# A change to a kernel

A Trainium2 kernel in raw Bass. Each change is traced through the code before it is run; then its result is given, and at the end why.

## The inputs

From the reference program:

~~~python
D_MODEL = 1024
BATCH = 1
SEQ = 512
DEPTH = 1
DEC_BATCH = 8
DEC_SEQ = 4
PAST_LEN = 4096
PAGE_SIZE = 128
D_CONV = D_MODEL
CONV_WIDTH = 31
CONV_BUF = CONV_WIDTH - 1
M_HEADS = 4
D_M = 2 * D_MODEL
DV = D_M // M_HEADS
DK = DV // 2
D_QK = M_HEADS * DK
D_FF = 4 * D_MODEL
CHUNK = 128
EPS = 1e-6
FGATE_BIAS_INIT = 3.0
IN_SIZES = (D_CONV, D_CONV, D_QK, D_QK, D_M, D_M, M_HEADS, M_HEADS, D_MODEL, D_MODEL)
D_IN = sum(IN_SIZES)
kernel_name = "conformer_mlstm_gated_hybrid_step"
_drawn_inputs = setup_inputs
def setup_inputs(seed: int = 0) -> dict:
    key = jax.random.key(seed)
    ks = jax.random.split(key, 32)
    nrm = jax.random.normal
    f32 = jnp.float32
    x_prompt = nrm(ks[0], (BATCH, SEQ, D_MODEL), f32)
    x_sample = nrm(ks[1], (DEC_BATCH, DEC_SEQ, D_MODEL), f32)
    state_conv = nrm(ks[2], (DEPTH, DEC_BATCH, CONV_BUF, D_CONV), f32)
    state_C = 0.1 * nrm(ks[3], (DEPTH, DEC_BATCH, M_HEADS, DV, DK), f32)
    state_n = 0.5 * nrm(ks[4], (DEPTH, DEC_BATCH, M_HEADS, DK), f32)
    state_m = nrm(ks[5], (DEPTH, DEC_BATCH, M_HEADS), f32)
    def gain(k, n):
        return 1.0 + 0.05 * nrm(k, (DEPTH, n), f32)
    f_start = sum(IN_SIZES[:7])
    b_in = 0.02 * nrm(ks[8], (DEPTH, D_IN), f32)
    b_in = b_in.at[:, f_start:f_start + M_HEADS].add(FGATE_BIAS_INIT)
    return {
        "x_prompt": x_prompt,
        "x_sample": x_sample,
        "state_conv": state_conv,
        "state_C": state_C,
        "state_n": state_n,
        "state_m": state_m,
        "g_pre_mix": gain(ks[6], D_MODEL),
        "w_in": nrm(ks[7], (DEPTH, D_MODEL, D_IN), f32) * D_MODEL ** -0.5,
        "b_in": b_in,
        "w_dw": nrm(ks[9], (DEPTH, CONV_WIDTH, D_CONV), f32) * CONV_WIDTH ** -0.5,
        "b_dw": 0.02 * nrm(ks[10], (DEPTH, D_CONV), f32),
        "g_cln": gain(ks[11], D_CONV),
        "b_cln": 0.02 * nrm(ks[12], (DEPTH, D_CONV), f32),
        "w_conv_out": nrm(ks[13], (DEPTH, D_CONV, D_MODEL), f32) * D_CONV ** -0.5,
        "g_mh": gain(ks[14], D_M),
        "w_m_out": nrm(ks[15], (DEPTH, D_M, D_MODEL), f32) * D_M ** -0.5,
        "w_o": nrm(ks[16], (DEPTH, D_MODEL, D_MODEL), f32) * D_MODEL ** -0.5,
        "g_post_mix": gain(ks[17], D_MODEL),
        "g_pre_ff": gain(ks[18], D_MODEL),
        "w_ff1": nrm(ks[19], (DEPTH, D_MODEL, D_FF), f32) * D_MODEL ** -0.5,
        "b_ff1": 0.02 * nrm(ks[20], (DEPTH, D_FF), f32),
        "w_ff2": nrm(ks[21], (DEPTH, D_FF, D_MODEL), f32) * D_FF ** -0.5,
        "b_ff2": 0.02 * nrm(ks[22], (DEPTH, D_MODEL), f32),
        "g_post_ff": gain(ks[23], D_MODEL),
    }
def setup_inputs(seed=0):
    import zlib
    import numpy as np
    out = dict(_drawn_inputs(seed))
    spreads = {}
    factors = {'b_cln': 5.042, 'b_ff1': 4.228, 'b_ff2': 6.01}
    for name, (base, spread) in spreads.items():
        noise = np.random.default_rng([zlib.crc32(name.encode()), seed]).standard_normal(out[name].shape)
        drawn = base * np.exp(spread * noise) if base else spread * noise
        out[name] = __import__('jax').numpy.asarray(drawn.astype(out[name].dtype))
    for name, factor in factors.items():
        out[name] = (out[name] * factor).astype(out[name].dtype)
    return out
~~~

## The kernel

This version passes the check below. Parts that the changes do not touch are left out, as marked.

~~~python
import concourse.bass as bass
from concourse import mybir
from contextlib import ExitStack
P = 128
D_MODEL = 1024
KT = D_MODEL // P
SEQ = 512
DEC_B, DEC_T = 8, 4
NS = DEC_B * DEC_T
TT = SEQ + NS
HALF = TT // 2
WIDTH = 31
HIST = WIDTH - 1
SROW = HIST + DEC_T
UCOLS = HIST + SEQ + DEC_B * SROW
HEADS = 4
DV, DK = 512, 256
VT, QT = DV // P, DK // P
ST = SEQ // P
EPS = 1e-6
CHUNK = KT * P
RING = 4
C_RING = 4
HID = 16
PERHEAD = 2 * QT + 2 * VT
C_GLU = 0
C_HEAD = C_GLU + 2 * KT
C_GATE = C_HEAD + HEADS * PERHEAD
C_CONV = C_GATE + 2 * KT
C_MEM = C_CONV + KT
C_OUT = C_MEM + 2 * KT
C_FF = C_OUT + KT
PERHALF = HID + 2 * KT
N_CHUNKS = C_FF + 2 * PERHALF
USES = ["q0", "q1", "k0", "k1", "v0", "kts", "v1", "v2", "v3", "v4",
        "o0", "cu0", "cu1", "o1", "cu2", "cu3", "o2", "cu4", "cu5", "o3", "cu6", "cu7",
        "pv0", "pv1", "pv2", "pv3", "cc01", "cc23"]
USES_HEAD = len(USES) // 2
BY_CHUNK = {"q0": 0, "q1": 1, "k0": 2, "k1": 3, "v4": 7, "o0": 8, "o1": 9, "o2": 10, "o3": 11}
BY_SLOT = [[n for n in USES[s::2] if n not in BY_CHUNK] for s in range(2)]
S_HEAD = KT
S_GATE = S_HEAD + HEADS * USES_HEAD
S_CONV = S_GATE + KT
S_MEM = S_CONV + KT // 2
S_OUT = S_MEM + KT // 2
S_FF = S_OUT + KT // 2
S_HALF = HID // 2 + KT // 2
COLS = {}
# ... lines 49 to 51 left out
                  ("g_pre_ff", 8), ("b_ff1", 32), ("b_ff2", 8), ("g_post_ff", 8)):
    COLS[_name] = _at
    _at += _n
N_COLS = _at
R_NEGM, R_M, R_WINTER, R_WK, R_DEC = 0, TT, 2 * TT, 2 * TT + NS, 2 * TT + 2 * NS
N_ROW = R_DEC + DEC_B
PT_AT = [0, 512, 896, 1152, 1280]
N_PT = 1280 + NS
ST_AT = [(0, 0), (1, 0), (2, 0), (1, 384), (2, 256)]
V_TAPS = [(4, 6), (6, 9), (9, 12), (12, 14)]
C_TAPS = [(16, 18), (18, 18), (18, 20), (20, 21), (21, 23), (23, 24), (24, 26), (26, 27)]
DVE_PER_HEAD = 145
class Steps:
    def __init__(self):
        self.n, self.off = 0, 0
    def loop(self, i, per):
        self.start, self.per, self.off = self.n, per, i * per
    def leave(self, turns):
        assert self.n - self.start == self.per, (self.n - self.start, self.per)
        self.n, self.off = self.start + self.per * turns, 0
    def add(self):
        self.n += 1
        return self.off + self.n
def hybrid_layer(nc, xT, wstream, w_gates, cols, b_gates, b_v, w_dw, hist, c_in, n_in, m_in,
                 yT, conv_p, conv_s, c_p, n_p, m_p, c_s, n_s, m_s):
    f32, f32r = mybir.dt.float32, mybir.dt.float32r
    ALU = mybir.AluOpType
    ACT = mybir.ActivationFunctionType
    X = mybir.AxisListType.X
    rows_dram = nc.dram_tensor("head_rows", (HEADS, N_ROW), f32, kind="Internal").ap()
    ctx = ExitStack()
    with ctx:
        cursor = [4224]
        def at(name, shape, dt, where=None):
            size = 4
            for n in shape[1:]:
                size *= n
            size = (size + 31) // 32 * 32
            where_ = cursor[0] if where is None else where
            t = nc.alloc_sbuf_tensor_at(name, shape, dt, offset=where_)
            if where is None:
                cursor[0] += size
            assert max(cursor[0], where_ + size) <= 229344, (name, cursor[0])
            return t
        wraw = at("wraw", [P, 2, KT, P], f32)
        whi = at("whi", [P, RING, KT, P], f32r)
        wlo = at("wlo", [P, RING, KT, P], f32r)
# ... lines 99 to 103 left out
        causal_s = at("causal_s", [NS, DEC_B, DEC_T], f32)
        own = at("own", [NS, DEC_B], f32)
        nold = at("nold", [P, HEADS, QT, DEC_B], f32)
        nnew = at("nnew", [P, HEADS, QT, DEC_B], f32)
        npn = at("npn", [P, HEADS, QT], f32)
        eps = at("eps", [P, 1], f32)
        acol = at("acol", [P, ST + 1, HEADS], f32)
        wkcol = at("wkcol", [NS, HEADS], f32)
        mcol = at("mcol", [NS, HEADS], f32)
        xa0 = cursor[0]
        ahi = at("ahi", [P, KT, TT], f32r)
        alo = at("alo", [P, KT, TT], f32r)
        mhi = at("mhi", [P, 2 * KT, TT], f32r, xa0)
        hm0 = cursor[0]
        hm = at("hm", [P, 2 * KT, TT], f32)
        mlo = at("mlo", [P, 2 * KT, TT], f32r, hm0)
        x0 = at("x0", [P, KT, TT], f32, hm0)
        g0 = hm0 + KT * TT * 4
        wg = at("wg", [P, KT, 36], f32, g0)
# ... lines 123 to 127 left out
        y = at("y", [P, KT, TT], f32, u0)
        tmp0 = cursor[0]
        vtok = at("vtok", [P, ST + 1, DV], f32)
        pt = at("pt", [P, N_PT], f32)
        kw = at("kw", [P, ST, DK], f32)
        hs0 = cursor[0]
        hs = at("hs", [NS, DV], f32)
        kwh = at("kwh", [NS, DK], f32r, hs0)
        kwl = at("kwl", [NS, DK], f32, hs0 + DK * 4)
        kws = at("kws", [NS, DK], f32, cursor[0])
        hsq = at("hsq", [NS, DV], f32)
        qT = at("qT", [P, QT, TT], f32)
        kT = at("kT", [P, QT, TT], f32)
        hb = at("hb", [P, N_ROW], f32)
        wkp = at("wkp", [P, ST], f32)
        bv = at("bv", [P, DV], f32, cursor[0])
        hr = at("hr", [P, 2, SEQ], f32)
        sg = at("sg", [P, TT], f32, cursor[0])
        sqh = at("sqh", [P, 2, SEQ], f32)
        sqacc = at("sqacc", [P, SEQ], f32)
        rden = at("rden", [P, SEQ], f32)
        qm = at("qm", [P, QT, DEC_B * 36], f32)
        qn = at("qn", [P, QT, NS], f32)
        kn = at("kn", [P, QT, NS], f32)
        nd = at("nd", [P, QT, DEC_B], f32)
        kr = at("kr", [P, QT, DEC_B], f32)
        cst = at("cst", [P, VT, DK], f32, cursor[0])
        kst = at("kst", [96, DEC_B, DK], f32r)
        vst = at("vst", [96, DV], f32r)
        sst = at("sst", [NS, 8], f32)
        accp = at("accp", [P, 2, SEQ], f32)
        accs = at("accs", [P, 2, NS], f32)
        crg = at("crg", [P, C_RING, QT, DV], f32)
        rw = tmp0
        row = {}
        for name in ("ig", "fg", "ex", "B", "a", "M", "one"):
# ... lines 164 to 170 left out
        late = tmp0
        bhi = at("bhi", [P, KT, TT], f32r, late)
        blo = at("blo", [P, KT, TT], f32r, late + KT * TT * 4)
        hidlo = at("hidlo", [P, HID, TT], f32r, late)
        late += 2 * KT * TT * 4
        yc = at("yc", [P, KT, TT], f32, late)
        late += KT * TT * 4
        sgm = at("sgm", [P, KT, TT], f32, late)
        late += KT * TT * 4
        fr = at("fr", [P, 4, TT], f32, late)
        late += 4 * TT * 4
        sqs = at("sqs", [P, TT], f32, late)
        rst = at("rst", [P, TT], f32, late + TT * 4)
        mu = at("mu", [P, TT], f32, tmp0)
        assert late + 2 * TT * 4 <= 229344
        psum = [ctx.enter_context(nc.psum_tensor(f"product{s}", [P, 2, 512], f32)) for s in range(2)]
        side = ctx.enter_context(nc.psum_tensor("side", [P, 4, 512], f32))
        def tok(ap):
            return ap.rearrange("p (a n) -> p a n", a=2)
        def sem(name):
            return ctx.enter_context(nc.semaphore(name))
        x_in = [sem(f"x_in{s}") for s in range(KT // 2)]
        const_in, gate_in, hist_in = sem("const_in"), sem("gate_in"), sem("hist_in")
        raw_in = [sem(f"raw_in{s}") for s in range(2)]
        hb_in, bv_in, x2_in = sem("hb_in"), sem("bv_in"), sem("x2_in")
        c_loaded = [sem(f"c_loaded{s}") for s in range(C_RING)]
        c_saved = [sem(f"c_saved{s}") for s in range(C_RING)]
        rows_out, conv_saved, cst_saved, small_saved, out_saved = (sem(n) for n in (
            "rows_out", "conv_saved", "cst_saved", "small_saved", "out_saved"))
        hi_done, lo_done, chunk_done = sem("hi_done"), sem("lo_done"), sem("chunk_done")
        ready = [sem(f"ready{s}") for s in range(2)]
        drained = [sem(f"drained{s}") for s in range(2)]
        pool_step, dve_step, act_step = sem("pool_step"), sem("dve_step"), sem("act_step")
        sq_ready, sq_added, sum_ready, stat_ready = sem("sq_ready"), sem("sq_added"), sem("sum_ready"), sem("stat_ready")
        ms_ready, root_ready = sem("ms_ready"), sem("root_ready")
        tile_ready, opnd_hi, opnd_lo = sem("tile_ready"), sem("opnd_hi"), sem("opnd_lo")
        gw_hi, gw_lo, gates_ready, fx_ready, ln_ready, rex_ready, rex_done, rows_ready, rowT_ready, rowT_used = (
            sem(n) for n in ("gw_hi", "gw_lo", "gates_ready", "fx_ready", "ln_ready", "rex_ready", "rex_done",
                             "rows_ready", "rowT_ready", "rowT_used"))
        sg_ready, u_done, head_done = sem("sg_ready"), sem("u_done"), sem("head_done")
        kt_ready, kt_used = sem("kt_ready"), sem("kt_used")
        st_ready, w_diag, w_ready, pt_ready = sem("st_ready"), sem("w_diag"), sem("w_ready"), sem("pt_ready")
        expm_ready, wkp_ready, vs_hi, vs_all, kh_ready, ops_ready = (sem(n) for n in (
            "expm_ready", "wkp_ready", "vs_hi", "vs_all", "kh_ready", "ops_ready"))
        den_ready, den_abs, sden_ready, sden_abs = sem("den_ready"), sem("den_abs"), sem("sden_ready"), sem("sden_abs")
# ... lines 216 to 228 left out
        def c(name, j):
            return col[:, bass.ds(COLS[name] + j, 1)]
        def tile(buf, j, lo=0, n=TT):
            return buf[:, bass.ds(j, 1), lo:lo + n]
        def wait_filled(eng, h, name):
            s = USES.index(name) % 2
            if name in BY_CHUNK:
                eng.wait_ge(chunk_done, PERHEAD * h + (C_HEAD + BY_CHUNK[name] + 1))
            else:
                eng.wait_ge(ready[s], len(BY_SLOT[s]) * h + (BY_SLOT[s].index(name) + 1))
            return s
        def wait_drained(eng, h, name):
            n = USES.index(name)
            eng.wait_ge(drained[n % 2], USES_HEAD * h + (S_HEAD + n // 2 + 1))
        def apart(eng):
            eng.nop(nofuse=True)
        def halves(ap):
            return ap.rearrange("p a (s n) -> p (a s) n", s=2)
        def slot(s):
            return psum[s][:, :, 0:HALF]
# ... lines 249 to 261 left out
            def load(first, last):
                with sp.Fori(first, last) as i:
                    for s in range(2):
                        sp.wait_ge(lo_done, 2 * i + (s - 1))
                        sp.dma_start(wraw[:, s, :, :],
                                     stream[bass.ds(i, 1), s, :, :, :].rearrange("a p k m -> p (a k) m")).then_inc(raw_in[s], 16)
# ... lines 268 to 316 left out
            def rows_load(h):
                pool.dma_start(hb[:, :], rows_dram[bass.ds(h, 1), :].broadcast_to([P, N_ROW])).then_inc(hb_in, 16)
            def bias_load(h):
                pool.dma_start(bv[:, :], b_v[bass.ds(h, 1), :].broadcast_to([P, DV])).then_inc(bv_in, 16)
            def state_load(h, b):
                s = b % C_RING
                pool.dma_start(crg[:, s, :, :], c_in5[bass.ds(h, 1), b, :, :, :].rearrange("a p k v -> p (a k) v")).then_inc(c_loaded[s], 16)
            def state_saved(h, b):
                pool.wait_ge(c_saved[b % C_RING], 16 * (DEC_B // C_RING) * h + 16 * (b // C_RING + 1))
            def states(h):
                for b in range(DEC_B):
                    wait_drained(pool, h, f"cu{b}")
                    apart(pool)
                    s = b % C_RING
                    pool.dma_start(c_s5[bass.ds(h, 1), b, :, :, :].rearrange("a p k v -> p (a k) v"), crg[:, s, :, :]).then_inc(c_saved[s], 16)
                    if 1 <= b and b - 1 + C_RING < DEC_B:
                        state_saved(h, b - 1)
                        state_load(h, b - 1 + C_RING)
            def prompt_state(h):
                for name in ("cc01", "cc23"):
                    wait_drained(pool, h, name)
                apart(pool)
                pool.dma_start(c_p[bass.ds(h, 1), :, :, :].rearrange("a v p k -> p (a v) k"), cst[:, :, :]).then_inc(cst_saved, 16)
# ... lines 340 to 375 left out
        def _(act):
            def hi(i, per, k):
                act.wait_ge(raw_in[k % 2], 8 * per * i + 16 * (k // 2 + 1))
                if k >= RING:
                    act.wait_ge(chunk_done, per * i + (k - RING + 1))
                act.activation(whi[:, k % RING, :, :], wraw[:, k % 2, :, :], ACT.Copy).then_inc(hi_done, 1)
            def squares(n, j, src, k, depth=2):
                if not isinstance(n, int) or n >= depth:
                    act.wait_ge(sq_added, n - (depth - 1))
                if not isinstance(n, int):
                    apart(act)
                act.activation(fr[:, k:k + 1, :], src, ACT.Square).then_inc(sq_ready, 1)
            def root(n, sums, count):
                act.wait_ge(sums, count)
                act.activation(tok(rst[:, :]), side[:, 0:2, 0:HALF], ACT.Ln, bias=eps[:, :], scale=1.0 / D_MODEL).then_inc(ms_ready, 1)
                act.wait_ge(ms_ready, n)
                act.activation(rst[:, :], rst[:, :], ACT.Exp, scale=-0.5).then_inc(root_ready, 1)
            def operand(j, n, dst):
                act.wait_ge(tile_ready, n + 1)
                act.activation(tile(dst, j), fr[:, 2 + j % 2:3 + j % 2, :], ACT.Copy).then_inc(opnd_hi, 1)
            for j in range(KT):
                act.wait_ge(x_in[j // 2], 16)
# ... lines 398 to 406 left out
            act.wait_ge(gate_in, 48)
            act.activation(wghi[:, :, :], wg[:, :, :], ACT.Copy).then_inc(gw_hi, 1)
            def glu(i):
                for k in range(4):
                    hi(i, 4, k + 3)
                    if k % 2 == 0:
                        j = 2 * i + k // 2
                        act.wait_ge(chunk_done, 4 * i + k + 1)
                        if k > 0:
                            act.wait_ge(drained[1], j)
                        act.activation(halves(sg[:, :].rearrange("p (a t) -> p a t", a=1)), slot(0), ACT.Sigmoid,
                                       bias=c("b_ug", j)).then_inc(drained[0], 1)
                act.wait_ge(drained[1], 2 * i + 2)
                act.wait_ge(chunk_done, 4 * i + 4)
            glu(0)
            act.wait_ge(fx_ready, 1)
            act.activation(row["ex"][:, :], row["fg"][:, :], ACT.Abs).then_inc(act_step, 1)
            act.wait_ge(act_step, 1)
            act.activation(row["ex"][:, :], row["ex"][:, :], ACT.Exp, scale=-1.0).then_inc(act_step, 1)
            act.wait_ge(act_step, 2)
            act.activation(row["ex"][:, :], row["ex"][:, :], ACT.Ln, bias=1.0).then_inc(ln_ready, 1)
            act.wait_ge(rex_ready, 3)
            act.activation(rout[:, R_WINTER:N_ROW], rout[:, R_WINTER:N_ROW], ACT.Exp).then_inc(rex_done, 1)
            with act.Fori(1, KT // 2) as i:
                glu(i)
            act.wait_ge(rowT_ready, 1)
            for s in range(ST + 1):
                n = P if s < ST else NS
                act.activation(acol[0:n, s, :], side[0:n, 3, 4 * s:4 * s + 4], ACT.Copy).then_inc(rowT_used, 1)
            act.activation(wkcol[:, :], side[0:NS, 3, 20:24], ACT.Copy).then_inc(rowT_used, 1)
            act.activation(mcol[:, :], side[0:NS, 3, 24:28], ACT.Exp, scale=-1.0).then_inc(rowT_used, 1)
            act.wait_ge(const_in, 48)
            with act.Fori(0, HEADS) as h:
                def use(name):
                    return wait_filled(act, h, name)
                def was_drained(name):
                    wait_drained(act, h, name)
                def split(k):
                    hi(h, PERHEAD, C_HEAD + k)
# ... lines 446 to 469 left out
                was_drained("kts")
                act.activation(kwh[:, :], kws[:, :], ACT.Copy).then_inc(kh_ready, 1)
                act.wait_ge(kh_ready, h + 1)
                act.wait_ge(kl_ready, h + 1)
                apart(act)
                for q in range(3):
                    part = kwl[:, :] if q == 2 else kwh[:, :].bitcast(f32)
                    for b in range(DEC_B):
                        act.activation(kst[NS * q:NS * (q + 1), b, :], part, ACT.Copy, scale=own[:, b:b + 1]).then_inc(kst_ready, 1)
                act.wait_ge(wkp_ready, h + 1)
                for half in range(2):
# ... lines 481 to 588 left out
                def down(i, ks):
                    for k in range(4):
                        if k in ks:
                            hi(i, 4, cf + HID + k + 3)
                        if k % 2 == 1:
                            j = 2 * i + k // 2
                            if f == 0:
                                act.wait_ge(chunk_done, 4 * i + (cf + HID + k + 1))
                                act.activation(halves(tile(sgm, j)), slot(k // 2), ACT.Identity, bias=c("b_ff2", j)).then_inc(drained[k // 2], 1)
                            else:
                                act.wait_ge(drained[k // 2], i + (sf + HID // 2 + 1))
                                squares(4 * KT + j, j, tile(y, j), k // 2)
# ... lines 601 to 607 left out
        def _(dve):
            V = nc.vector
            st = Steps()
            def mark(ins):
                ins.then_inc(dve_step, 1)
                return st.add()
            def lo(i, per, k):
                dve.wait_ge(hi_done, per * i + (k + 1))
                V.tensor_tensor(wlo[:, k % RING, :, :], wraw[:, k % 2, :, :], whi[:, k % RING, :, :].bitcast(f32),
                                ALU.subtract).then_inc(lo_done, 1)
            def add_square(n, k, base=None):
                dve.wait_ge(sq_ready, n + 1)
                if base is None:
                    dve.wait_ge(sq_added, n)
                V.tensor_tensor(sqs[:, :], sqs[:, :], fr[:, k, :], ALU.add).then_inc(sq_added, 1)
            rst3 = rst[:, :].rearrange("p (a t) -> p a t", a=1)
            def operands(n, m, src, gain, dst_hi, dst_lo, between={}):
                def make(j):
                    if j >= 2:
                        dve.wait_ge(opnd_lo, m + j - 1)
                    V.scalar_tensor_tensor(fr[:, 2 + j % 2:3 + j % 2, :], tile(src, j), c(gain, j), rst3, ALU.mult,
                                           ALU.mult).then_inc(tile_ready, 1)
# ... lines 630 to 645 left out
            def glu(i):
                for k in range(4):
                    lo(i, 4, k + 3)
                    if k % 2 == 1:
                        j = 2 * i + k // 2
                        dve.wait_ge(chunk_done, 4 * i + k + 1)
                        dve.wait_ge(drained[0], j + 1)
                        V.scalar_tensor_tensor(tile(u, j, HIST, HALF), psum[1][:, 0:1, 0:HALF], c("b_ua", j),
                                               sg[:, 0:HALF].rearrange("p (a t) -> p a t", a=1), ALU.add, ALU.mult).then_inc(u_done, 1)
                        V.scalar_tensor_tensor(tile(u, j, HIST + HALF, SEQ - HALF), psum[1][:, 1:2, 0:SEQ - HALF], c("b_ua", j),
                                               sg[:, HALF:SEQ].rearrange("p (a t) -> p a t", a=1), ALU.add, ALU.mult).then_inc(u_done, 1)
                        new = tile(u, j, HIST + SEQ, DEC_B * SROW).rearrange("p a (b r) -> p (a b) r", r=SROW)[:, :, HIST:SROW]
                        V.scalar_tensor_tensor(new, psum[1][:, 1, SEQ - HALF:HALF].rearrange("p (b t) -> p b t", t=DEC_T),
                                               c("b_ua", j), sg[:, SEQ:TT].rearrange("p (b t) -> p b t", t=DEC_T),
                                               ALU.add, ALU.mult).then_inc(drained[1], 1)
# ... lines 661 to 694 left out
            dve.wait_ge(rex_done, 1)
            dve.wait_ge(dve_step, st.n)
            V.tensor_copy(row["one"][:, 0:4], row["one"][:, 4:8]).then_inc(rows_ready, 1)
            with dve.Fori(1, KT // 2) as i:
# ... lines 699 to 705 left out
            with dve.Fori(0, HEADS) as h:
                st.loop(h, DVE_PER_HEAD)
                hh = bass.ds(h, 1)
                def use(name):
                    return wait_filled(dve, h, name)
                def was_drained(name):
                    wait_drained(dve, h, name)
                def split(k):
                    lo(h, PERHEAD, C_HEAD + k)
                def taps(first, last):
                    for tap in range(first, last):
                        for q in range(2):
                            w = wdw[:, bass.ds(2 * h + q, 1), tap].rearrange("p a -> p (a)")
                            src = tile(u, 2 * h + q, tap, SEQ)
                            ssrc = tile(u, 2 * h + q, HIST + SEQ, DEC_B * SROW).rearrange("p a (b r) -> p (a b) r", r=SROW)[:, :, tap:tap + DEC_T]
                            ap, sp_ = accp[:, q:q + 1, :], accs[:, q, :].rearrange("p (b t) -> p b t", t=DEC_T)
                            for kind, (sum_, rows) in enumerate(((ap, src), (sp_, ssrc))):
                                if tap == 0:
                                    ins = V.tensor_scalar(sum_, rows, w, c("b_dw", 2 * h + q), ALU.mult, ALU.add)
                                else:
                                    dve.wait_ge(dve_step, conv_at[2 * q + kind])
                                    ins = V.scalar_tensor_tensor(sum_, rows, w, sum_, ALU.mult, ALU.add)
                                conv_at[2 * q + kind] = mark(ins)
                conv_at = [0] * 4
                split(3)
                s = use("q0")
                V.tensor_scalar(halves(qT[:, 0:1, :]), slot(s), c("b_q", 2 * h), DK ** -0.5, ALU.add, ALU.mult).then_inc(drained[s], 1)
                taps(0, 2)
                split(4)
                s = use("q1")
                V.tensor_scalar(halves(qT[:, 1:2, :]), slot(s), c("b_q", 2 * h + 1), DK ** -0.5, ALU.add, ALU.mult).then_inc(drained[s], 1)
                dve.wait_ge(hb_in, 16 * h + 16)
                for s in range(ST):
# ... lines 739 to 746 left out
                    V.tensor_tensor(qd[kk], qT[:, kk, SEQ:TT].rearrange("p (b t) -> p b t", t=DEC_T),
                                    hb[:, R_WINTER:R_WK].rearrange("p (b t) -> p b t", t=DEC_T), ALU.mult).then_inc(ops_ready, 1)
                split(5)
                dve.wait_ge(ops_ready, 5 * h + 2)
                for kk in range(QT):
                    V.tensor_tensor(qn[:, kk, :].rearrange("p (b t) -> p b t", t=DEC_T), qd[kk],
                                    nold[:, hh, kk, :].rearrange("p a (b c) -> p (a b) c", c=1).broadcast_to([P, DEC_B, DEC_T]),
                                    ALU.mult).then_inc(ops_ready, 1)
                split(6)
                taps(2, 4)
                split(7)
                was_drained("k1")
                n = 0
                for kk in range(QT):
                    n = mark(V.tensor_tensor(kn[:, kk, :], kT[:, kk, SEQ:TT], hb[:, R_WK:R_DEC], ALU.mult))
                for kk in range(QT):
                    n = mark(V.tensor_tensor(nd[:, kk, :], nold[:, hh, kk, :].rearrange("p a b -> p (a b)"), hb[:, R_DEC:N_ROW], ALU.mult))
                dve.wait_ge(dve_step, n)
                for kk in range(QT):
                    n = mark(V.tensor_reduce(kr[:, kk, :], kn[:, kk, :].rearrange("p (b t) -> p b t", t=DEC_T), X, ALU.add))
                dve.wait_ge(dve_step, n)
                for kk in range(QT):
                    V.tensor_tensor(nnew[:, hh, kk, :].rearrange("p a b -> p (a b)"), nd[:, kk, :], kr[:, kk, :], ALU.add).then_inc(nn_ready, 1)
                dve.wait_ge(bv_in, 16 * h + 16)
                for s_ in range(ST + 1):
                    s = use(f"v{s_}")
                    n_ = P if s_ < ST else NS
                    V.tensor_tensor(vtok[0:n_, s_, :], psum[s][0:n_, 0, :], bv[0:n_, :], ALU.add).then_inc(drained[s], 1)
                    if s_ == 0:
                        s = use("kts")
                        V.tensor_scalar(kws[:, :], psum[s][0:NS, 0, 0:DK], wkcol[:, hh], None, ALU.mult).then_inc(drained[s], 1)
                        dve.wait_ge(kh_ready, h + 1)
                        V.tensor_tensor(kwl[:, :], kws[:, :], kwh[:, :].bitcast(f32), ALU.subtract).then_inc(kl_ready, 1)
                    if s_ < ST:
                        taps(*V_TAPS[s_])
                split(8)
                dve.wait_ge(vs_hi, h + 1)
                V.tensor_tensor(vst[NS:2 * NS, :], vtok[0:NS, ST, :], vst[0:NS, :].bitcast(f32), ALU.subtract).then_inc(ops_ready, 1)
                taps(14, 16)
                dve.wait_ge(st_ready, 5 * h + 5)
                for s in range(ST + 1):
                    dve.wait_ge(w_ready, 8 * h + ST + s)
                    bank, at_ = ST_AT[s]
                    n_, w_ = (P, SEQ - P * s) if s < ST else (NS, NS)
                    d = pt[0:n_, PT_AT[s]:PT_AT[s] + w_]
                    V.tensor_tensor(d, d, side[0:n_, bank, at_:at_ + w_], ALU.mult).then_inc(pt_ready, 1)
                split(9)
                split(10)
                for k in range(VT):
# ... lines 796 to 802 left out
                    for b in (2 * k, 2 * k + 1):
                        s = use(f"cu{b}")
                        V.scalar_tensor_tensor(crg[:, b % C_RING, :, :], crg[:, b % C_RING, :, :], hb[:, R_DEC + b:R_DEC + b + 1],
                                               psum[s][:, :, :], ALU.mult, ALU.add).then_inc(drained[s], 1)
                        if b == 1:
                            dve.wait_ge(dve_step, n2)
                            n = mark(V.reciprocal(rden[:, :], rden[:, :]))
                            n2 = mark(V.reciprocal(sst[:, 1:2], sst[:, 0:1]))
                        else:
                            taps(*C_TAPS[b])
                dve.wait_ge(snum_ready, h + 1)
                dve.wait_ge(dve_step, n2)
                V.tensor_scalar(hs[:, :], side[0:NS, 3, :], sst[:, 1:2], None, ALU.mult).then_inc(hs_ready, 1)
                dve.wait_ge(dve_step, n)
                for k in range(VT):
                    s = use(f"pv{k}")
                    if k >= 2:
                        dve.wait_ge(hsq_ready, VT * h + (k - 1))
                    V.tensor_tensor(hr[:, k % 2, :], psum[s][:, 0, :], rden[:, :], ALU.mult).then_inc(drained[s], 1)
                    was_drained(f"pv{k}")
                    d = tile(hm, 4 * h + k, 0, SEQ)
# ... lines 824 to 833 left out
                dve.wait_ge(conv_saved, 16 * 2 * KT)
                dve.wait_ge(dve_step, conv_at[3])
                apart(dve)
                for q in range(2):
# ... lines 838 to 844 left out
                dve.wait_ge(std_ready, h + 1)
                dve.wait_ge(dve_step, m)
                apart(dve)
                for k in range(VT):
# ... lines 849 to 913 left out
            def scaled(gain, j):
                V.scalar_tensor_tensor(tile(y, j), tile(y, j), c(gain, j), rst3, ALU.mult, ALU.mult).then_inc(y_scaled, 1)
# ... lines 916 to 940 left out
                def down(i, ks):
                    for k in range(4):
                        if k in ks:
                            lo(i, 4, cf + HID + k + 3)
                        if k % 2 == 1 and f == 1:
                            s, j = k // 2, 2 * i + k // 2
                            dve.wait_ge(chunk_done, 4 * i + (cf + HID + k + 1))
                            V.tensor_tensor(halves(tile(y, j)), slot(s), halves(tile(sgm, j)), ALU.add).then_inc(drained[s], 1)
                            dve.wait_ge(sq_ready, j + (4 * KT + 1))
                            dve.wait_ge(sq_added, j + 4 * KT)
                            V.tensor_tensor(sqs[:, :], sqs[:, :], fr[:, s, :], ALU.add).then_inc(sq_added, 1)
# ... lines 952 to 963 left out
        def _(pe):
            def mm(out, lhsT, rhs, start, stop, check=False):
                return pe.matmul(out, lhsT, rhs, start=start, stop=stop, skip_group_check=check)
            def part(s, w, xhi, xlo, kt, first=True, last=True, x_at=0):
                for n, (a, b) in enumerate(((whi, xhi), (whi, xlo), (wlo, xhi))):
                    for g in range(2):
                        ins = mm(psum[s][:, g, 0:HALF], a[:, w, kt, :], b[:, x_at + kt, HALF * g:HALF * (g + 1)],
                                 first and kt == 0 and n == 0, last and kt == KT - 1 and n == 2)
                return ins
            def product(s, w, xhi, xlo, first=True, last=True, x_at=0, arrive=None):
                for kt in range(KT):
                    if arrive is not None:
                        pe.wait_ge(arrive[0], arrive[1] + kt + 1)
                    ins = part(s, w, xhi, xlo, kt, first, last, x_at)
                return ins
            def two_products(xhi, xlo, count):
                for kt in range(KT):
                    pe.wait_ge(opnd_lo, count + kt + 1)
                    for s in range(2):
                        ins = part(s, s, xhi, xlo, kt)
                        if kt == KT - 1:
                            ins.then_inc(chunk_done, 1)
            def sum_of_squares(n):
                for j in range(KT):
                    pe.wait_ge(sq_ready, n + j + 1)
                    for g in range(2):
                        ins = mm(side[:, g, 0:HALF], ones[:, :], fr[:, j % 4, HALF * g:HALF * (g + 1)], j == 0, j == KT - 1)
                    ins.then_inc(sq_added, 1)
            def ring(i, per, k):
                pe.wait_ge(lo_done, per * i + (k + 1))
                return k % RING
            def free(s, n):
                pe.wait_ge(drained[s], n)
            def column_sums(src, banks):
                for g in range(2):
                    ins = mm(side[:, banks + g, 0:HALF], ones[:, :], src[:, HALF * g:HALF * (g + 1)], True, True)
                return ins
            pe.wait_ge(pool_step, 15)
            sum_of_squares(0)
            def glu(i, k):
                s, j = k % 2, 2 * i + k // 2
                w = ring(i, 4, k)
                free(s, j)
                product(s, w, ahi, alo).then_inc(chunk_done, 1)
            ring(0, 4, 1)
            two_products(ahi, alo, 0)
# ... lines 1010 to 1020 left out
            with pe.Fori(1, KT // 2) as i:
                for k in range(4):
                    glu(i, k)
            pe.wait_ge(rows_ready, 1)
            for s in range(ST + 1):
                n_ = P if s < ST else NS
                pe.transpose(side[0:n_, 3, 4 * s:4 * s + 4], row["a"][:, P * s:P * s + n_], ident[0:4, 0:4])
            pe.transpose(side[0:NS, 3, 20:24], rout[:, R_WK:R_DEC], ident[0:4, 0:4])
            pe.transpose(side[0:NS, 3, 24:28], rout[:, R_M + SEQ:R_M + TT], ident[0:4, 0:4]).then_inc(rowT_ready, 1)
            with pe.Fori(0, HEADS) as h:
                def use(name):
                    n = USES.index(name)
                    free(n % 2, USES_HEAD * h + (S_HEAD + n // 2))
                    return n % 2
                def was_drained(name):
                    wait_drained(pe, h, name)
                def chunk(name, k):
                    w = ring(h, PERHEAD, C_HEAD + k)
                    s = use(name)
                    product(s, w, ahi, alo).then_inc(chunk_done, 1)
                for k, name in enumerate(("q0", "q1", "k0", "k1")):
                    chunk(name, k)
                def values(q, chunks):
                    s = USES.index(f"v{q}") % 2
                    n_ = P if q < ST else NS
                    n = 0
                    for kt in range(KT):
                        for a, b in ((whi, ahi), (whi, alo), (wlo, ahi)):
                            ins = mm(psum[s][0:n_, 0, P * chunks.start:P * chunks.stop].rearrange("p (c m) -> p c m", m=P),
                                     b[:, kt, P * q:P * q + n_], a[:, chunks.start:chunks.stop, kt, :], n == 0, n == 3 * KT - 1)
                            n += 1
                    return ins
                s = use("v0")
                for places in (range(0, 2), range(2, 4)):
                    for k in places:
                        ring(h, PERHEAD, C_HEAD + 4 + k)
                    ins = values(0, places)
                ins.then_inc(ready[s], 1)
                was_drained("k1")
                s = use("kts")
                for kk in range(QT):
                    ins = pe.transpose(psum[s][0:NS, 0, P * kk:P * (kk + 1)], kT[:, kk, SEQ:TT], ident[:, :])
                ins.then_inc(ready[s], 1)
                was_drained("q0")
                was_drained("q1")
                apart(pe)
                for half in range(2):
                    for q in range(2):
                        for kk in range(QT):
                            t = P * (2 * half + q)
                            ins = pe.transpose(side[:, half, DK * q + P * kk:DK * q + P * (kk + 1)], kT[:, kk, t:t + P], ident[:, :])
                    ins.then_inc(kt_ready, 1)
                for q in range(1, ST + 1):
                    s = use(f"v{q}")
                    ins = values(q, range(4))
                    if q < ST:
                        ins.then_inc(ready[s], 1)
                    else:
                        ins.then_inc(chunk_done, 4)
                pe.wait_ge(kt_used, ST * h + ST)
                apart(pe)
                for q in range(ST + 1):
                    bank, at_ = ST_AT[q]
                    n_, w_ = (P, SEQ - P * q) if q < ST else (NS, NS)
                    for kk in range(QT):
                        ins = mm(side[0:n_, bank, at_:at_ + w_], kT[:, kk, P * q:P * q + n_], qT[:, kk, P * q:P * q + w_],
                                 kk == 0, kk == QT - 1)
                    ins.then_inc(st_ready, 1)
                for k in range(VT):
# ... lines 1090 to 1103 left out
                    for b in (2 * k, 2 * k + 1):
# ... lines 1105 to 1111 left out
                        for kk in range(QT):
                            ins = mm(psum[s][:, kk, :], kst[:, b, P * kk:P * (kk + 1)], vst[:, :], True, True)
                        ins.then_inc(ready[s], 1)
                for k in range(VT):
                    s = use(f"pv{k}")
                    for q in range(ST):
                        ins = mm(psum[s][:, 0, P * q:SEQ], vtok[:, q, P * k:P * (k + 1)], pt[:, PT_AT[q]:PT_AT[q] + SEQ - P * q],
                                 q == 0, q == ST - 1)
                    ins.then_inc(ready[s], 1)
                pe.wait_ge(sden_abs, h + 1)
                for kk in range(QT):
# ... lines 1123 to 1125 left out
                for half in range(2):
                    s = use(("cc01", "cc23")[half])
                    for r in range(2):
                        for q in range(ST):
                            v = P * (2 * half + r)
                            ins = mm(psum[s][:, 0, DK * r:DK * (r + 1)], vtok[:, q, v:v + P], kw[:, q, :], q == 0, q == ST - 1)
                    ins.then_inc(ready[s], 1)
                pe.wait_ge(hsum_ready, 3 * h + 3)
                mm(side[:, 1, :], ones[:, :], sqacc[:, :], True, True).then_inc(ss_ready, 1)
                pe.wait_ge(hs_norm, h + 1)
                apart(pe)
# ... lines 1137 to 1139 left out
            def alternate(i, k, c0, s0, xhi, xlo, arrive=None):
                w = ring(i, 4, c0 + k)
                free(k % 2, 2 * i + (s0 + k // 2))
                product(k % 2, w, xhi, xlo, arrive=arrive).then_inc(chunk_done, 1)
# ... lines 1144 to 1162 left out
            def double(i, k, c0, s0, xhi, xlo, made):
                w = ring(i, 4, c0 + k)
                s = k // 2
                if k % 2 == 0:
                    free(s, i + s0)
                arrive = (made[0], made[1] + KT * k) if k < 2 else None
                product(s, w, xhi, xlo, k % 2 == 0, k % 2 == 1, KT * (k % 2), arrive).then_inc(chunk_done, 1)
# ... lines 1170 to 1197 left out
def kernel(x_prompt, x_sample, state_conv, state_C, state_n, state_m, g_pre_mix, w_in, b_in, w_dw, b_dw, g_cln, b_cln,
# ... lines 1199 to 1206 left out
    def chunks(m, rows=0):
        m = m[rows:rows + D_MODEL]
        return m.reshape(KT, P, m.shape[1] // P, P).transpose(2, 1, 0, 3)
# ... lines 1210 to 1234 left out
    ins = dict(
        xT=tokens.T.reshape(KT, P, TT).transpose(1, 0, 2), wstream=wstream, w_gates=w_gates, cols=cols, b_gates=b_gates,
        b_v=bi[o_v:o_o].reshape(HEADS, DV), w_dw=arr(w_dw)[0].T.reshape(KT, P, WIDTH).transpose(1, 0, 2),
        hist=arr(state_conv)[0].transpose(2, 0, 1).reshape(KT, P, DEC_B, HIST).transpose(1, 0, 2, 3),
        c_in=arr(state_C)[0].transpose(1, 0, 3, 2).reshape(HEADS * DEC_B, QT, P, DV).transpose(0, 2, 1, 3),
        n_in=arr(state_n)[0].reshape(DEC_B, HEADS, QT, P).transpose(3, 1, 2, 0),
# ... lines 1241 to 1245 left out
    for name, a in ins.items():
        arrays["in_" + name] = np.ascontiguousarray(a)
        aps[name] = nc.dram_tensor("in_" + name, a.shape, mybir.dt.float32, kind="ExternalInput").ap()
    for name, shape in outs.items():
        aps[name] = nc.dram_tensor("out_" + name, shape, mybir.dt.float32, kind="ExternalOutput").ap()
# ... lines 1251 to 1262 left out
~~~

## The check

Each version is built for the chip and then run in the instruction-level simulator with its race detector on. The run must end, and the outputs must be finite and agree with the reference within bounds. A version can fail by a data race, a semaphore race, a deadlock, NaN or inf, wrong values, a read of memory that it has not written, or a refusal by the build. The simulator fills memory that was never written with NaN and refuses most reads of bytes that still belong to an earlier tile.

## Change 1, to the kernel above

~~~diff
--- before.py
+++ after.py
@@ -58,9 +58,9 @@
 PT_AT = [0, 512, 896, 1152, 1280]
 N_PT = 1280 + NS
 ST_AT = [(0, 0), (1, 0), (2, 0), (1, 384), (2, 256)]
-V_TAPS = [(4, 6), (6, 9), (9, 12), (12, 14)]
-C_TAPS = [(16, 18), (18, 18), (18, 20), (20, 21), (21, 23), (23, 24), (24, 26), (26, 27)]
-DVE_PER_HEAD = 145
+V_TAPS = [(5, 8), (8, 10), (10, 13), (13, 15)]
+C_TAPS = [(18, 20), (20, 20), (20, 22), (22, 23), (23, 25), (25, 26), (26, 27), (27, 27)]
+DVE_PER_HEAD = 146
 class Steps:
     def __init__(self):
         self.n, self.off = 0, 0
@@ -110,6 +110,8 @@
         acol = at("acol", [P, ST + 1, HEADS], f32)
         wkcol = at("wkcol", [NS, HEADS], f32)
         mcol = at("mcol", [NS, HEADS], f32)
+        asmp = at("asmp", [P, KT, 2, NS], f32r, cursor[0])
+        rst = at("rst", [P, TT], f32)
         xa0 = cursor[0]
         ahi = at("ahi", [P, KT, TT], f32r)
         alo = at("alo", [P, KT, TT], f32r)
@@ -134,8 +136,6 @@
         hs = at("hs", [NS, DV], f32)
         kwh = at("kwh", [NS, DK], f32r, hs0)
         kwl = at("kwl", [NS, DK], f32, hs0 + DK * 4)
-        kws = at("kws", [NS, DK], f32, cursor[0])
-        hsq = at("hsq", [NS, DV], f32)
         qT = at("qT", [P, QT, TT], f32)
         kT = at("kT", [P, QT, TT], f32)
         hb = at("hb", [P, N_ROW], f32)
@@ -151,6 +151,8 @@
         kn = at("kn", [P, QT, NS], f32)
         nd = at("nd", [P, QT, DEC_B], f32)
         kr = at("kr", [P, QT, DEC_B], f32)
+        kws = at("kws", [NS, DK], f32, cursor[0])
+        hsq = at("hsq", [NS, DV], f32, cursor[0])
         cst = at("cst", [P, VT, DK], f32, cursor[0])
         kst = at("kst", [96, DEC_B, DK], f32r)
         vst = at("vst", [96, DV], f32r)
@@ -180,9 +182,7 @@
         fr = at("fr", [P, 4, TT], f32, late)
         late += 4 * TT * 4
         sqs = at("sqs", [P, TT], f32, late)
-        rst = at("rst", [P, TT], f32, late + TT * 4)
         mu = at("mu", [P, TT], f32, tmp0)
-        assert late + 2 * TT * 4 <= 229344
         psum = [ctx.enter_context(nc.psum_tensor(f"product{s}", [P, 2, 512], f32)) for s in range(2)]
         side = ctx.enter_context(nc.psum_tensor("side", [P, 4, 512], f32))
         def tok(ap):
@@ -203,6 +203,7 @@
         pool_step, dve_step, act_step = sem("pool_step"), sem("dve_step"), sem("act_step")
         sq_ready, sq_added, sum_ready, stat_ready = sem("sq_ready"), sem("sq_added"), sem("sum_ready"), sem("stat_ready")
         ms_ready, root_ready = sem("ms_ready"), sem("root_ready")
+        asmp_ready = sem("asmp_ready")
         tile_ready, opnd_hi, opnd_lo = sem("tile_ready"), sem("opnd_hi"), sem("opnd_lo")
         gw_hi, gw_lo, gates_ready, fx_ready, ln_ready, rex_ready, rex_done, rows_ready, rowT_ready, rowT_used = (
             sem(n) for n in ("gw_hi", "gw_lo", "gates_ready", "fx_ready", "ln_ready", "rex_ready", "rex_done",
@@ -419,6 +420,9 @@
                 act.wait_ge(drained[1], 2 * i + 2)
                 act.wait_ge(chunk_done, 4 * i + 4)
             glu(0)
+            act.wait_ge(opnd_lo, KT)
+            for q, part in enumerate((ahi, alo)):
+                act.activation(asmp[:, :, q, :], part[:, :, SEQ:TT].bitcast(f32), ACT.Copy).then_inc(asmp_ready, 1)
             act.wait_ge(fx_ready, 1)
             act.activation(row["ex"][:, :], row["fg"][:, :], ACT.Abs).then_inc(act_step, 1)
             act.wait_ge(act_step, 1)
@@ -753,7 +757,7 @@
                                     nold[:, hh, kk, :].rearrange("p a (b c) -> p (a b) c", c=1).broadcast_to([P, DEC_B, DEC_T]),
                                     ALU.mult).then_inc(ops_ready, 1)
                 split(6)
-                taps(2, 4)
+                taps(2, 5)
                 split(7)
                 was_drained("k1")
                 n = 0
@@ -770,8 +774,12 @@
                 dve.wait_ge(bv_in, 16 * h + 16)
                 for s_ in range(ST + 1):
                     s = use(f"v{s_}")
-                    n_ = P if s_ < ST else NS
-                    V.tensor_tensor(vtok[0:n_, s_, :], psum[s][0:n_, 0, :], bv[0:n_, :], ALU.add).then_inc(drained[s], 1)
+                    if s_ < ST:
+                        V.tensor_tensor(vtok[:, s_, :], psum[s][:, 0, :], bv[:, :], ALU.add).then_inc(drained[s], 1)
+                    else:
+                        n = mark(V.tensor_tensor(vtok[0:NS, ST, :], psum[s][0:NS, 0, :], bv[0:NS, :], ALU.add))
+                        dve.wait_ge(dve_step, n)
+                        V.tensor_tensor(vtok[0:NS, ST, :], psum[s][NS:2 * NS, 0, :], vtok[0:NS, ST, :], ALU.add).then_inc(drained[s], 1)
                     if s_ == 0:
                         s = use("kts")
                         V.tensor_scalar(kws[:, :], psum[s][0:NS, 0, 0:DK], wkcol[:, hh], None, ALU.mult).then_inc(drained[s], 1)
@@ -782,7 +790,7 @@
                 split(8)
                 dve.wait_ge(vs_hi, h + 1)
                 V.tensor_tensor(vst[NS:2 * NS, :], vtok[0:NS, ST, :], vst[0:NS, :].bitcast(f32), ALU.subtract).then_inc(ops_ready, 1)
-                taps(14, 16)
+                taps(15, 18)
                 dve.wait_ge(st_ready, 5 * h + 5)
                 for s in range(ST + 1):
                     dve.wait_ge(w_ready, 8 * h + ST + s)
@@ -1027,6 +1035,7 @@
                 pe.transpose(side[0:n_, 3, 4 * s:4 * s + 4], row["a"][:, P * s:P * s + n_], ident[0:4, 0:4])
             pe.transpose(side[0:NS, 3, 20:24], rout[:, R_WK:R_DEC], ident[0:4, 0:4])
             pe.transpose(side[0:NS, 3, 24:28], rout[:, R_M + SEQ:R_M + TT], ident[0:4, 0:4]).then_inc(rowT_ready, 1)
+            pe.wait_ge(asmp_ready, 2)
             with pe.Fori(0, HEADS) as h:
                 def use(name):
                     n = USES.index(name)
@@ -1042,7 +1051,7 @@
                     chunk(name, k)
                 def values(q, chunks):
                     s = USES.index(f"v{q}") % 2
-                    n_ = P if q < ST else NS
+                    n_ = P
                     n = 0
                     for kt in range(KT):
                         for a, b in ((whi, ahi), (whi, alo), (wlo, ahi)):
@@ -1072,11 +1081,13 @@
                     ins.then_inc(kt_ready, 1)
                 for q in range(1, ST + 1):
                     s = use(f"v{q}")
-                    ins = values(q, range(4))
                     if q < ST:
-                        ins.then_inc(ready[s], 1)
-                    else:
-                        ins.then_inc(chunk_done, 4)
+                        values(q, range(4)).then_inc(ready[s], 1)
+                for kt in range(KT):
+                    for a in (whi, wlo):
+                        ins = mm(psum[s][0:2 * NS, 0, :].rearrange("p (c m) -> p c m", m=P), asmp[:, kt, :, :].rearrange("p a t -> p (a t)"), a[:, :, kt, :],
+                                 kt == 0 and a is whi, kt == KT - 1 and a is wlo)
+                ins.then_inc(chunk_done, 4)
                 pe.wait_ge(kt_used, ST * h + ST)
                 apart(pe)
                 for q in range(ST + 1):
~~~

### Trace

1. The hunks, in order.
 - `V_TAPS`, `C_TAPS` and the `taps(...)` calls shift; `DVE_PER_HEAD` goes from 145 to 146.
 - `asmp` [128, 8, 2, 32] f32r is placed at `cursor[0]` without moving the cursor. `rst` is then allocated at the same address and does move it.
 - `kws` and `hsq` leave their place after `hs`. Both now start at the address of `cst` and `kst`.
 - The old `rst` and its assert go.
 - New semaphore `asmp_ready`. ACT copies the sample columns of `ahi` and `alo` into `asmp`; PE waits for 2.
 - DVE forms the v4 rows with two adds, from PSUM partitions 0:32 and 32:64.
 - PE computes v4 with 16 matmuls of 64 output rows, in place of `values(4, ...)`.

2. Taps. The DVE order is (0,2), (2,5), (5,8), (8,10), (10,13), (13,15), (15,18), (18,20), b=1 skipped with (20,20), (20,22), (22,23), (23,25), (25,26), (26,27), (27,27). No tap is missing or doubled, and the end is 27 as before. Tap marks are unchanged in number.

3. Marks. The one added `mark` is the first v4 add, so 145 + 1 = 146. `leave` asserts that count. The second add increments `drained[s]`, not `dve_step`. The variable `n` is reassigned by the reciprocal at b == 1 before the printed `dve.wait_ge(dve_step, n)` ahead of the pv loop.

4. Space. `rst` adds 2176 bytes before `tmp0`; removing `hsq`'s own slot takes 2048 off the head area. From `tmp0`, the head area through `crg` was 83296 bytes and is now 81248. With the shift its end moves up by 128. The late area was 82688 and is now 80512, so its end stays. The printed buffers before `tmp0`, with `u` taken as 8*814*4 = 26048, come to about 141760 plus lines 99 to 103. Those need constants, `wdw`, `ident` and the like, roughly 3.3 KB against about 4.2 KB left. The full total cannot be formed. The removed assert is covered by the one inside `at`.

5. Does `asmp` on top of `rst` destroy a live value? `asmp` takes 8*2*32*4 = 2048 bytes of 2176. ACT waits `opnd_lo` at 8. Each such increment follows the `tile_ready` multiply that read `rst3`, through `opnd_hi` from ACT, so the eighth comes after the last read of the first normalisation. The old `rst` lay at 80512 to 82688 from `tmp0`, inside `crg` (66912 to 83296), so the passing code could not keep it through the heads. Later roots wait on sums that PE issues after its head loop, behind the last `asmp` matmul in PE's in-order matmul stream. Closed by `act.wait_ge(opnd_lo, KT)` at the front and by the sums at the back.

6. Are `asmp`'s contents complete? q=0 copies `ahi[:, :, 512:544]` and q=1 copies `alo`. Both were finished by `opnd_lo` 8: `alo` directly, `ahi` because the low part depends on it. Two increments meet `pe.wait_ge(asmp_ready, 2)`, placed once before the head loop. ACT reaches its copies after `glu(0)`, which needs nothing from the PE head loop, so no cycle forms.

7. v4 on PE. At q = 4 the loop still calls `use("v4")`, index 9, so s = 1 and the free wait stays. lhsT is [128, 64], rhs is [128, 4, 128], output `psum[1][0:64, 0, :]`, 512 fp32 in one bank. Start is set only at kt 0 with `whi`, clearing quadrants 0 and 1; stop at kt 7 with `wlo`. Chunks 4 to 7 of a head sit in ring slots 0 to 3, since 16 and 12 are multiples of 4, and v0 already waited for their low parts. `chunk_done` still rises by 4 after the last read of the ring. Rows 0:32 hold xhi(whi+wlo) and rows 32:64 hold xlo(whi+wlo). Their sum adds only the tiny xlo*wlo.

8. v4 on DVE. The first add reads PSUM 0:32 and `bv`; DVE waits for its mark; the second reads PSUM 32:64 and `vtok` at partition 0. That is one PSUM input and one SBUF input, so neither the single-PSUM-input rule nor the quadrant rule for two SBUF inputs is touched. In the Trainium skill's VectorE page the compiler's check compares the SBUF inputs' starts only. The same-engine read after write has its semaphore wait. `drained[1]` rises after both reads, and `vst` waits on `vs_hi`, which must follow it.

9. `kws` on `kst` within a head: `kws` is 1024 bytes, the bytes of `kst[:, 0]` on partitions 0:32. DVE writes it, ACT reads it into `kwh`, DVE reads it for `kwl`. ACT writes `kst` only after `act.wait_ge(kh_ready, h + 1)` and `act.wait_ge(kl_ready, h + 1)`. Both readers are finished, so this pair is ordered.

10. `kws` of head h against head h-1. PE's reads of `kst` ended before DVE consumed cu7. `hsq` shared an address with `kws` before, so that order already existed. `cst` is new: Pool's DMA from it increments `cst_saved`, and DVE must not write `kws` before that. The printed DVE lines wait on `hb_in`, `was_drained("k1")`, `bv_in` and `ready`, none of them `cst_saved`. `kst` already overlapped `cst`, so the old code needed a wait before the `kst` writes. From `was_drained("kts")` onward ACT has none, so it lies earlier: in ACT, in Pool or in DVE's left-out lines. If before ACT's k1 drain, or before Pool's loads of `hb` or `bv`, DVE inherits it, and if in DVE ahead of the `kws` write, DVE has it itself; if in ACT between the k1 drain and `was_drained("kts")`, DVE does not. Lines 340 to 375, 446 to 469 and 739 to 746 are left out, so this stays open.

11. `hsq` against `kst` and `cst` in one head. `hs_ready` comes after DVE used cu7, so `kst` is dead by then. `hsq` and the writes of `cst` (drain of cc01 and cc23) now share 2048 bytes. Safety needs `hsq` finished before the first `cst` write. The cc matmuls come after pv, and `hs` is made before pv, which favours that order. The line with the `hsq` write is left out.

12. After the heads, `cst` from `tmp0` is at 50240 to 54336, where it was at 52288. It now also touches `yc` tile 7 (50048 to 52224), not only `sgm`. The order of the last cst save against `yc` is in unseen lines; `sgm` already needed such a wait.

13. Weighing. Arithmetic, counts, operands and the `asmp` handshake all hold. The riskiest new access is the write of `kws` over `cst` while its save may be in flight; the printed cover is only the chain through `was_drained("k1")` and the `hb_in` and `bv_in` loads. If a fault exists it would be a data race on that region. No printed line shows one, so a pass is forecast with real doubt.

Verdict before the run: it passes the check (chance of passing: 66 in 100).

### Result

The version passed the check.

## Why change 1 passed

A near version read memory that it had not written, or went out of bounds:

~~~text
RuntimeError: Attempt to read data for sbuf tensor qT_87 (id: 44) accessed memory that's potentially conflicting with
  - kws_86 (line 91, 
~~~

From that version to this one:

~~~diff
--- before.py
+++ after.py
@@ -137,5 +137,4 @@
         kwh = at("kwh", [NS, DK], f32r, hs0)
         kwl = at("kwl", [NS, DK], f32, hs0 + DK * 4)
-        kws = at("kws", [NS, DK], f32, cursor[0])
         qT = at("qT", [P, QT, TT], f32)
         kT = at("kT", [P, QT, TT], f32)
@@ -153,4 +152,5 @@
         nd = at("nd", [P, QT, DEC_B], f32)
         kr = at("kr", [P, QT, DEC_B], f32)
+        kws = at("kws", [NS, DK], f32, cursor[0])
         hsq = at("hsq", [NS, DV], f32, cursor[0])
         cst = at("cst", [P, VT, DK], f32, cursor[0])
~~~

The easiest place to break was the new home of `kws`. `at(..., cursor[0])` gives an explicit offset and does not move the cursor, so `kws` lies over whatever is allocated next. Before the change that was `hsq`, which took its own 2048 bytes.

The near version moved `hsq` away but left `kws` in front of `qT`. The 1024 bytes of `kws` then lay on `qT[:, 0, 0:256]`, partitions 0 to 31. DVE writes `kws` at `kts`. PE reads `qT` later, in the score matmuls `mm(side[0:n_, bank, at_:at_ + w_], kT..., qT...)`. The message names `qT_87` against `kws_86`; which instruction read is likely one of these. The rule that most reads may not touch bytes another tensor has taken comes from the check and the message.

Here `kws` stands after `kr`, on the first 1024 bytes of `cst` and `kst`. `qT`, `kT` and `hb` begin clear of it. ACT writes `kst` only after `act.wait_ge(kh_ready, h + 1)` and `act.wait_ge(kl_ready, h + 1)`, which follow both readers of `kws`. The order against the previous head's save of `cst` rests on left-out lines; the race detector reported nothing there.

On a chip the near placement would likely overwrite queries; not run.

The trace in hindsight. The forecast was right. Step 9 decided the printed part: both readers of `kws` finish before `kst` is written. The trace never compared `kws` with `qT`, the pair that broke the near version, though step 1 placed it correctly.

Step 4 is false in "come to about 141760": that total omits the new `rst`. With it the printed buffers, `u` included, come to 143936, leaving 4160 bytes for the left-out ones.

Steps 10, 11 and 12 rested on left-out lines. The pass settles in the simulator that the `cst` save, the `hsq` accesses and the later `yc` writes are ordered well enough. It also settles that the space fits, since the assertion in `at` held.

To carry over. When a buffer placed at the allocator's cursor without moving it shares bytes with the next allocation, and that next allocation is moved, find what now follows it and check that the new neighbour is dead from the first write to the last read.
